# A change to a kernel

A Trainium2 kernel in raw Bass. Each change is traced through the code before it is run; then its result is given, and at the end why.

## The inputs

From the reference program:

~~~python
D_MODEL = 1024
BATCH = 1
SEQ = 256
DEPTH = 1
D_MIX = D_MODEL
ATTN_WIDTH = D_MIX // 2
N_DIFF_HEADS = 4
DIFF_HEAD_DIM = ATTN_WIDTH // (2 * N_DIFF_HEADS)
DIFF_V_DIM = 2 * DIFF_HEAD_DIM
ATTN_QK = N_DIFF_HEADS * 2 * DIFF_HEAD_DIM
POOL_WIDTH = D_MIX - ATTN_WIDTH
POOL_WINDOWS = (2, 4, 8, 16)
N_POOL_GROUPS = len(POOL_WINDOWS)
POOL_GROUP_DIM = POOL_WIDTH // N_POOL_GROUPS
D_IN_PROJ = 2 * ATTN_QK + ATTN_WIDTH + POOL_WIDTH
ROPE_THETA = 500000.0
ROPE_DIM = DIFF_HEAD_DIM // 4
Q_BLOCK = 128
N_EXPERTS = 32
TOP_K = 4
D_EXPERT = D_MODEL
SWIGLU_LIMIT = 7.0
SWIGLU_ALPHA = 1.702
MOE_BLOCK = 128
PLE_DIM = 256
EPS = 1e-6
N_Q_HEADS = 8
N_KV_HEADS = 2
GROUP = N_Q_HEADS // N_KV_HEADS
HEAD_DIM = 64
ROT_DIM = HEAD_DIM // 4
WINDOW = 128
ATTN_BLOCK = 128
ATTN_WIDTH_2 = N_Q_HEADS * HEAD_DIM
KV_WIDTH = N_KV_HEADS * HEAD_DIM
HGRN_HEADS = 4
HGRN_KEY_DIM = 128
HGRN_VAL_DIM = 128
HGRN_KEY_WIDTH = HGRN_HEADS * HGRN_KEY_DIM
HGRN_WIDTH = HGRN_HEADS * HGRN_VAL_DIM
def setup_inputs(seed=0):
    out = dict(first_inputs(seed))
    for name, value in second_inputs(seed + 1).items():
        if name != "x":
            out[name + "_2"] = value
    return out
def setup_inputs(seed=0):
    import zlib
    import numpy as np
    out = dict(_drawn_inputs(seed))
    spreads = {}
    factors = {'lam_k2': 5.372,
     'b_gate': 3.732,
     'b_up': 8.0,
     'b_down': 6.212,
     'ple_gate_norm': 6.747,
     'ple_post_norm': 5.24,
     'norm1_w_2': 4.134,
     'q_norm_w_2': 8.0,
     'k_norm_w_2': 7.299,
     'attn_sinks_2': 200.0,
     'hgrn_lower_bounds_2': 2.836,
     'hgrn_norm_w_2': 20.326,
     'b_router_group_2': 64.0,
     'b_router_expert_2': 64.0,
     'norm2_w_2': 8.0,
     'w_router_group_2': 3.638,
     'w_router_expert_2': 3.527,
     'w_gate_experts_2': 3.305,
     'w_up_experts_2': 3.115,
     'w_down_experts_2': 3.111}
    for name, (base, spread) in spreads.items():
        noise = np.random.default_rng([zlib.crc32(name.encode()), seed]).standard_normal(out[name].shape)
        drawn = base * np.exp(spread * noise) if base else spread * noise
        out[name] = __import__('jax').numpy.asarray(drawn.astype(out[name].dtype))
    for name, factor in factors.items():
        out[name] = (out[name] * factor).astype(out[name].dtype)
    return out
~~~

## The kernel

This version passes the check below. Parts that the changes do not touch are left out, as marked.

~~~python
import math
from contextlib import ExitStack
import numpy as np
import concourse.bass as bass
from concourse import mybir
from concourse.bass import ds
F32 = mybir.dt.float32
I32 = mybir.dt.int32
BF16 = mybir.dt.bfloat16
ALU = mybir.AluOpType
ACT = mybir.ActivationFunctionType
X = mybir.AxisListType.X
# ... lines 13 to 15 left out
D = 1024
DC = D // P
EPS = 1e-6
NEG = -1.0e30
E = 32
# ... lines 21 to 28 left out
LEVELS = 7
LAMBDA_INIT = 0.8 - 0.6 * math.exp(-0.3 * 0)
A_NORM, F_NORM, G_NORM, N1_NORM, N2_NORM = range(5)
NORM_NTH = (1, 5, 7, 8, 11)
QK_NTH, SUB_NTH, EMB_NTH, QK2_NTH, HG_NTH = (2, 3), 4, 6, 9, 10
BIAS_AT, EMB_AT, EXTRA_AT = 9, 13, 18
Q, K, U, V = range(4)
def two_blocks(nc, w, out):
    ctx = ExitStack()
    sems = {}
    def sem(name):
        if name not in sems:
            sems[name] = ctx.enter_context(nc.semaphore(name))
        return sems[name]
    def sb(name, shape, dt=F32):
        return ctx.enter_context(nc.sbuf_tensor(name, shape, dt))
    with ctx:
# ... lines 46 to 52 left out
        ps = ctx.enter_context(nc.psum_tensor("ps", [P, 8, 512], F32))
# ... lines 54 to 85 left out
        def bank(k):
            return ps[:, k, :]
# ... lines 88 to 106 left out
        wrt = moe[:, 0:256].rearrange("p (c e) -> p c e", c=DC)
        wrt2 = Z[:, 0, 4096:4608].rearrange("p (c e) -> p c e", c=DC)
# ... lines 109 to 122 left out
        one_hot = moe[:, 1256:1384].rearrange("p (a s) -> p a s", a=TT)
        gated = moe[:, 1384:1640].rearrange("p (a n) -> p a n", a=TT)
        back = moe[:, 1640:1896]
        picked = moe[:, 1896:2408]
# ... lines 127 to 130 left out
        rows = (xT_flat[:, 1024:1536], moe[:, 3432:3688])
# ... lines 132 to 136 left out
        X_PE = {name: n + 1 for n, name in enumerate(("gathered", "turned", "gate", "up", "hid", "down", "back"))}
        X_DVE = {name: n + 1 for n, name in enumerate(("one_hot", "picked", "min", "clip", "prod", "hidden", "gated"))}
        X_ACT = {name: n + 1 for n, name in enumerate(("rows", "sigmoid", "hid", "y"))}
# ... lines 140 to 145 left out
        front += [(w["w_out"][0].rearrange("(c p) n -> p c n", p=P)[:, :, 512 * k:512 * (k + 1)], DC, 512) for k in range(2)]
# ... lines 147 to 150 left out
        def chunks(name, lo, n):
            return w[name][0].rearrange("(c p) n -> p c n", p=P)[:, :, lo:lo + n], DC, n
# ... lines 153 to 170 left out
        QUAD, TRIPLE = 4, 3
        ROUND = (QUAD, TRIPLE)
# ... lines 173 to 190 left out
                    pieces += [v[:, 0:SLOT], v[:, SLOT:2 * SLOT]]
                v = src(DOWNS[0], "a (j p c) n -> p j (a c n)", j=2)
                pieces += [v[:, 0, :], v[:, 1, :]]
            else:
                pieces = [src(GATES[1], "a (p c) n -> p (a c n)"), src(UPS[1], "a (p c) n -> p (a c n)"),
                          src(DOWNS[1], "a (p j) n -> p (a j n)")]
            return [(i, place(k, u, i), piece) for i, piece in enumerate(pieces)]
# ... lines 198 to 208 stand in the diff
            return p * len(steps) + last
        def done_by(q, who, step):
            return sem(f"m_{who}_{step}" if q[0] == "m" else q + who)
        def after(eng, k, q, who, step, p):
            eng.wait_ge(done_by(q, who, step), count(k, q, who, step, p))
        def stage(eng, k, q, n, name):
            used = sem(f"used{k + 1}" if q[0] == "m" else f"over_used{k}")
            eng.wait_ge(used, n * PER[k] + (LAST[k][name] + 1))
# ... lines 217 to 239 left out
        totals, at = [fg], 0
        for level in range(LEVELS - 1):
            n = T * 4 >> (level + 1)
            totals.append(hq[:, at:at + n])
            at += n
# ... lines 245 to 248 left out
        def _(sp):
# ... lines 250 to 276 left out
            def fill_first():
# ... lines 278 to 287 left out
                        sp.wait_ge(sem("used1"), i - 1)
# ... lines 289 to 293 left out
                        sp.wait_ge(sem("used1"), p * 6 + (i - 7))
# ... lines 295 to 297 left out
                with sp.Fori(1, E // QUAD) as n:
                    for u in range(QUAD):
                        fill_listed(n * QUAD + u, u)
            def fill_second():
                for u in range(TRIPLE):
                    for i, home, src in expert_loads(1, u, u):
                        if home < SLOTS:
                            sp.wait_ge(sem("dense2"), last_use[home])
# ... lines 306 to 308 left out
                def fill_expert(e, at, freed_by):
                    for i, home, src in expert_loads(1, e, at, lambda k, at, i: second_place(3 * at + i)[0]):
# ... lines 311 to 314 left out
                        if at == E - 1 and i > 0:
# ... lines 316 to 341 left out
            for i, ((src, c, n), _) in enumerate(middle):
                s = i % SLOTS
                if i < SLOTS:
                    sp.wait_ge(sem("used1"), last_in_first[s] + 1)
                else:
                    sp.wait_ge(sem("dense2"), middle[i - SLOTS][1])
# ... lines 348 to 445 left out
        def _(act):
# ... lines 447 to 492 left out
            for a in range(TT):
                act.wait_ge(sem("qk_turned"), 2 * a + 1)
                act.copy(qkT[:, 0:4, a * P:(a + 1) * P],
                         bank(4 + 2 * a).rearrange("p (g t) -> p g t", g=4)).then_inc(sem("q_copied"), 1)
            act.wait_ge(sem("pooled"), 1)
            for g in range(2):
                act.copy(poolT[:, 2 * g:2 * g + 2, :], bank(2 + g).rearrange("p (g t) -> p g t", g=2)).then_inc(sem("pool_copied"), 1)
# ... lines 500 to 511 left out
            for a in range(TT):
                act.wait_ge(sem("mix_turned"), a + 1)
                act.copy(xT[:, 4:8, a * P:(a + 1) * P],
                         bank(2 + a).rearrange("p (g t) -> p g t", g=4)).then_inc(sem("mix_copied_act"), 1)
            act.wait_ge(sem("w_turned"), 2)
            act.copy(wT[:, 4:8, :], bank(7).rearrange("p (g q) -> p g q", g=4)).then_inc(sem("w_copied_act"), 1)
# ... lines 518 to 520 left out
            act.copy(xT[:, 0:4, P:2 * P], bank(7).rearrange("p (g t) -> p g t", g=4)).then_inc(sem("mix_copied_act"), 1)
            def experts(k, ready):
                norm((F_NORM, N2_NORM)[k], ready)
                act.wait_ge(sem("partial"), k + 1)
                act.copy(parts[k], bank(4)[:, 0:T]).then_inc(sem("partial_copied"), 1)
# ... lines 526 to 534 left out
                if k == 0:
                    act.wait_ge(sem("gates_turned"), 1)
                    act.copy(gates_T, bank(7)[0:E, 0:T]).then_inc(sem("gates_copied"), 1)
                def sigmoid(q, p, n):
                    if k == 0:
                        after(act, k, q, "dve", "gate_min", p)
                        act.activation(act_t, act_g, ACT.Sigmoid, scale=1.702).then_inc(done_by(q, "act", "sigmoid"), 1)
                    else:
                        stage(act, k, q, n, "gate_up")
                        act.activation(act_t2, bank(4)[:, 0:P], ACT.Sigmoid).then_inc(done_by(q, "act", "sigmoid"), 1)
                def leave_back(q, p):
                    after(act, k, q, "pe", "back", p)
                    act.copy(back, bank(7)[:, 0:T]).then_inc(done_by(q, "act", "back"), 1)
                def leave_hid(q, p):
                    after(act, k, q, "pe", "hid", p)
                    lo, n = ((T, T), (0, P))[k]
                    act.copy(hid[:, lo:lo + n], bank(7)[:, T:T + n]).then_inc(done_by(q, "act", "hid"), 1)
                def leave_y(q, p, n):
                    stage(act, k, q, n, "down")
                    act.copy(y[:, 0:(512, 256)[k]], bank((7, 5)[k])[:, 0:(512, 256)[k]]).then_inc(done_by(q, "act", "y"), 1)
                def leave_rows(q, p):
                    after(act, k, q, "pe", "gathered", p)
                    act.copy(rows[k], bank(6)[:, 0:(512, 256)[k]]).then_inc(done_by(q, "act", "rows"), 1)
                q = f"m{k}_"
                leave_rows(q, 0)
                if k == 0:
                    def chained(p):
                        sigmoid(q, p, p)
                        leave_back(q, p)
                        leave_rows(q, p + 1)
                        leave_hid(q, p)
                        leave_y(q, p, p)
                    with act.Fori(0, EMB_AT) as p:
                        chained(p)
                    act.wait_ge(sem("p_turned"), 1)
                    act.copy(pT, bank(5).rearrange("p (c t) -> p c t", c=2)).then_inc(sem("p_copied"), 1)
# ... lines 571 to 576 left out
                    with act.Fori(EMB_AT, EXTRA_AT) as p:
                        chained(p)
                    p = EXTRA_AT
                    act.wait_ge(sem("x_pe"), X_PE["gathered"])
                    act.copy(rows[0][:, 0:256], bank(6)[:, 0:256]).then_inc(sem("x_act"), 1)
                    sigmoid(q, p, p)
                    leave_back(q, p)
                    act.wait_ge(sem("x_dve"), X_DVE["min"])
                    act.activation(x_t, x_g, ACT.Sigmoid, scale=1.702).then_inc(sem("x_act"), 1)
                    leave_hid(q, p)
                    act.wait_ge(sem("x_pe"), X_PE["hid"])
                    act.copy(x_hid, bank(6)[:, 0:256]).then_inc(sem("x_act"), 1)
                    act.wait_ge(sem("x_pe"), X_PE["down"])
                    act.copy(y[:, 0:512], bank(7)).then_inc(done_by(q, "act", "y"), 1)
                    leave_rows(q, p + 1)
                    act.wait_ge(sem("used1"), 6 * p + 6)
                    act.copy(x_back, bank(5)[:, 256:512])
                    for t in range(4):
# ... lines 595 to 602 stand in the diff
                        leave_back(q, p)
                        leave_rows(q, p + 1)
                        leave_hid(q, p)
                        leave_y(q, p, p)
                    leave_back(q, E - 1)
                    sigmoid(q, E - 1, E - 1)
                    leave_hid(q, E - 1)
                    leave_y(q, E - 1, E - 1)
                act.wait_ge(sem("list"), k + 1)
                n = act.value_load(lst[0:1, 0:1], min_val=0, max_val=NLIST)
                if k == 1:
                    after(act, k, q, "pe", "scattered", E - 1)
                with act.If(n > 0):
                    with act.Fori(0, n) as p:
                        q = f"o{k}_"
                        leave_rows(q, p)
                        sigmoid(q, p, p)
                        leave_back(q, p)
                        leave_hid(q, p)
                        leave_y(q, p, p)
                        if k == 1:
                            after(act, k, q, "pe", "scattered", p)
                if k == 1:
                    for b in range(2, 4):
                        act.copy(h[:, :, T * b:T * (b + 1)], bank(b).rearrange("p (a n) -> p a n", a=TT)).then_inc(sem("d2_copied"), 1)
# ... lines 628 to 631 left out
            norm(G_NORM, lambda a: act.wait_ge(sem("moe_out"), 2 * a + 2))
            act.wait_ge(sem("rstd"), 2)
            def leave_gate(b):
                a, n = b // 2, b % 2
                act.wait_ge(sem("dense2"), b + 1)
# ... lines 637 to 641 left out
            def leave(i):
                act.wait_ge(sem("dense2"), 5 + i)
                b, a = bank(i % 2), i % 2
                by_row = rstd[:, a:a + 1]
                if i < 2:
                    ins = act.activation(Z[:, a, 0:512].rearrange("p (i j d) -> p j i d", i=4, j=2),
                                         b.rearrange("p (j i d) -> p j i d", j=2, i=4), ACT.Identity, scale=by_row)
                elif i < 4:
                    ins = act.activation(Z[:, a, 512:768], b[:, 0:256], ACT.Identity, scale=by_row)
                elif i < 12:
                    lo = 768 + 512 * ((i - 8) // 2)
                    ins = act.activation(Z[:, a, lo:lo + 512], b, ACT.Identity, scale=by_row)
                else:
                    lo = 1792 + 512 * ((i - 12) // 2)
                    ins = act.activation(Z[:, a, lo:lo + 512], b, ACT.Sigmoid, scale=by_row)
                ins.then_inc(sem("d2_copied"), 1)
            for i in range(4):
                leave(i)
# ... lines 660 to 667 left out
            for i in range(8, 12):
                leave(i)
# ... lines 670 to 678 left out
            for i in range(12, 18):
                leave(i)
            act.wait_ge(sem("g_silu"), 2)
            for i in range(18, 20):
                leave(i)
# ... lines 684 to 688 left out
            for b in (1, 3):
                act.wait_ge(sem("mix_turned"), 4 + b + 1)
                act.copy(xT[:, 4:8, (b // 2) * P:(b // 2 + 1) * P],
# ... lines 692 to 694 left out
        def _(dve):
# ... lines 696 to 701 left out
            def norm(k):
# ... lines 703 to 708 left out
                for b in range(4):
                    a, half = b // 2, b % 2
                    dve.wait_ge(sem("norm_turned"), 4 * k + b + 1)
                    tt(xT[:, 4 * half:4 * half + 4, a * P:(a + 1) * P], bank(b).rearrange("p (c t) -> p c t", c=4),
                       gcol[:, k, 4 * half:4 * half + 4, None].broadcast_to([P, 4, P]), ALU.mult)\
                        .then_inc(sem("norm_xT"), 1)
# ... lines 715 to 732 left out
            for b in range(4):
                a, half = b // 2, b % 2
                dve.wait_ge(sem("norm_turned"), b + 1)
                tt(xT[:, 4 * half:4 * half + 4, a * P:(a + 1) * P], bank(4 + b).rearrange("p (c t) -> p c t", c=4),
                   gcol[:, A_NORM, 4 * half:4 * half + 4, None].broadcast_to([P, 4, P]), ALU.mult)\
                    .then_inc(sem("norm_xT"), 1)
# ... lines 739 to 830 left out
            def residual(k, b):
# ... lines 832 to 834 left out
                else:
                    dve.wait_ge(sem("dense2"), 33 + b)
                v = h[:, a, 512 * n:512 * n + 512]
                tt(v, bank(((4, 5, 0, 1), (4, 5, 6, 7))[k][b]), v, ALU.add).then_inc(sem("residual"), 1)
            def leave_turned(k, b):
                n, a = b // 2, b % 2
                dve.wait_ge(sem("norm_turned"), 4 * (F_NORM, N2_NORM)[k] + b + 1)
                tt(hT[:, 4 * n:4 * n + 4, a * P:(a + 1) * P], bank(TURN_BANKS[k][b]).rearrange("p (c t) -> p c t", c=4),
                   gchunk[:, k, 4 * n:4 * n + 4, None].broadcast_to([P, 4, P]), ALU.mult).then_inc(sem("norm_xT"), 1)
            def experts(k):
# ... lines 845 to 908 left out
                def choose(q, r):
                    for a in range(TT):
                        ts(one_hot[:, a, 0:CAPS[k]], iota[:, 0:CAPS[k]], rank[:, a, ds(r, 1)], rstd[:, a:a + 1],
                           ALU.is_equal, ALU.mult)\
                            .then_inc(done_by(q, "dve", "one_hot"), 1)
                def choose_bias(q, e):
                    if k == 0:
                        dve.tensor_copy(pick_bias, sel[:, ds(e, 1)].broadcast_to([P, CAP])).then_inc(done_by(q, "dve", "bias"), 1)
                def gather(q, p):
# ... lines 918 to 920 left out
                    tt(picked[:, 0:DC * CAPS[k]].rearrange("p (c j s) -> p c j s", **by_chunk),
                       bank(6)[:, 0:DC * CAPS[k]].rearrange("p (c j s) -> p c j s", **by_chunk),
                       gcol[:, (F_NORM, N2_NORM)[k], :].rearrange("p (j c) -> p c j", **by_chunk)[:, :, :, None]
                       .broadcast_to([P, c, DC // c, CAPS[k]]), ALU.mult).then_inc(done_by(q, "dve", "picked"), 1)
                def gate(q, p, e, r):
                    for a in range(TT):
                        ts(gated[:, a].rearrange("p (j s) -> p j s", s=CAPS[k]),
                           iota[:, None, 0:CAPS[k]].broadcast_to([P, P // CAPS[k], CAPS[k]]), rank[:, a, ds(r, 1)],
                           gat[:, a, ds(e, 1)], ALU.is_equal, ALU.mult).then_inc(done_by(q, "dve", "gated"), 1)
                def activate(q, p, n, ready=None):
                    ready = ready or (lambda name: stage(dve, k, q, n, name))
                    if k == 0:
                        ready("gate")
                        ts(act_g, bank(4), 7.0, None, ALU.min).then_inc(done_by(q, "dve", "gate_min"), 1)
                        ready("up")
                        ts(act_h, bank(5), 7.0, -7.0, ALU.min, ALU.max).then_inc(done_by(q, "dve", "clip"), 1)
                        after(dve, k, q, "dve", "gate_min", p)
                        after(dve, k, q, "dve", "clip", p)
                        stt(out=act_h, in0=act_h, scalar=1.0, in1=act_g, op0=ALU.add, op1=ALU.mult)\
                            .then_inc(done_by(q, "dve", "prod"), 1)
                        after(dve, k, q, "dve", "prod", p)
                        after(dve, k, q, "act", "sigmoid", p)
                        tt(act_h, act_h, act_t, ALU.mult).then_inc(done_by(q, "dve", "hidden"), 1)
                    else:
                        after(dve, k, q, "act", "sigmoid", p)
                        tt(act_g2, act_t2, bank(4)[:, 0:P], ALU.mult).then_inc(done_by(q, "dve", "prod"), 1)
                        after(dve, k, q, "dve", "prod", p)
                        tt(act_h2, act_g2, bank(4)[:, P:2 * P], ALU.mult)\
                            .then_inc(done_by(q, "dve", "hidden"), 1)
                def leave(q, p):
                    if k == 0:
                        after(dve, k, q, "pe", "hid", p)
                        dve.tensor_copy(hid[:, 0:T], bank(5)[:, 0:T]).then_inc(done_by(q, "dve", "hid"), 1)
# ... lines 954 to 957 left out
                fits, start, before, first, below = (few[0:E, c:c + 1] for c in (18, 24 if k == 0 else 18, 25, 26, 27))
# ... lines 959 to 973 left out
                if k == 0:
                    step(dve.tensor_copy(few[0:E, 24:26], bank(7)[0:E, 400:402]))
                    dve.wait_ge(sem("listing_dve"), 1)
                    step(stt(out=first, in0=before, scalar=0.0, in1=fits, op0=ALU.is_equal, op1=ALU.mult))
                    step(ts(below, before, 1.0, None, ALU.min))
# ... lines 979 to 991 left out
                if k == 0:
# ... lines 993 to 995 left out
                    step(ts(own, found, -float(E - 1 - EXTRA_AT), float(E - 1 - EXTRA_AT), ALU.mult, ALU.add))
                    step(tt(own, own, chosen, ALU.add))
                    ts(rank_of, own, float(E - NO_RANK), found, ALU.add, ALU.mult)
                    step(ts(gap, own, -1.0, float(E - 1 - EXTRA_AT), ALU.mult, ALU.add))
# ... lines 1000 to 1003 left out
                    step(dve.tensor_copy(moved[:, EXTRA_AT:EXTRA_AT + 1], own))
# ... lines 1005 to 1013 left out
                if k == 0:
                    dve.wait_ge(sem("list"), 1)
                    def at(p):
                        return dve.value_load(lst[0:1, ds(p + ORDER, 1)], min_val=0, max_val=E - 1)
                    def chained(p):
                        own_e, next_e = at(p), at(p + 1)
                        gate(q, p, own_e, own_e)
                        choose(q, next_e)
                        activate(q, p, p)
                        choose_bias(q, next_e)
                        leave(q, p)
                        gather(q, p + 1)
                    def chained_with_extra(p):
                        def x_done(ins):
                            ins.then_inc(sem("x_dve"), 1)
                        own_e, next_e = at(p), at(p + 1)
                        r = dve.value_load(lst[0:1, RANK_OF_EXTRA:RANK_OF_EXTRA + 1], min_val=0, max_val=NO_RANK)
                        gate(q, p, own_e, own_e)
                        for a in range(TT):
                            ins = ts(one_hot[:, a, 0:CAP2], iota[:, 0:CAP2], rank[:, a, ds(r, 1)], rstd[:, a:a + 1],
                                     ALU.is_equal, ALU.mult)
                        x_done(ins)
                        dve.wait_ge(sem("x_pe"), X_PE["turned"])
# ... lines 1037 to 1042 left out
                        activate(q, p, p, lambda name: dve.wait_ge(sem("x_pe"), X_PE[name]))
                        dve.wait_ge(sem("used1"), 6 * p + 4)
                        x_done(ts(x_g, bank(6)[:, 0:256], 7.0, None, ALU.min))
                        x_done(ts(x_h, bank(6)[:, 256:512], 7.0, -7.0, ALU.min, ALU.max))
                        leave(q, p)
# ... lines 1048 to 1050 left out
                        dve.wait_ge(sem("x_act"), X_ACT["sigmoid"])
                        x_done(tt(x_h, x_h, x_t, ALU.mult))
                        choose_bias(q, next_e)
                        after(dve, 0, q, "pe", "back", p)
# ... lines 1055 to 1061 left out
                    with dve.Fori(0, EMB_AT) as p:
                        chained(p)
                    for a in range(TT):
                        dve.wait_ge(sem("emb_dense"), a + 1)
                        dve.tensor_copy(emb[a], ps[:, 4:6, :].rearrange("p b n -> p (b n)")).then_inc(sem("emb_copied"), 1)
                    dve.wait_ge(sem("emb_sumsq"), 2)
                    ts(qms[:, 0:2], qss[:, 0:2], 1.0 / D, EPS, ALU.mult, ALU.add).then_inc(sem("mean_sq"), 1)
                    dve.wait_ge(sem("root"), EMB_NTH)
                    step(dve.reciprocal(qrs[:, 0:2], qrt[:, 0:2]))
                    for a in range(TT):
                        ins = stt(out=emb[a], in0=emb[a], scalar=qrs[:, a:a + 1], in1=post, op0=ALU.mult, op1=ALU.mult)
                    step(ins)
# ... lines 1074 to 1082 stand in the diff
                        if ahead:
                            choose(q, p + 1)
                        activate(q, p, p)
                        if ahead:
                            gather(q, p + 1)
                    with dve.Fori(0, E - 1) as p:
                        chained(p)
                    chained(E - 1, False)
                n = dve.value_load(lst[0:1, 0:1], min_val=0, max_val=NLIST)
                after(dve, k, q, "pe", "scattered", E - 1)
                q = f"o{k}_"
                with dve.If(n > 0):
                    with dve.Fori(0, n) as p:
# ... lines 1096 to 1100 left out
                        gate(q, p, e, r)
                        activate(q, p, p)
                        leave(q, p)
                        after(dve, k, q, "pe", "scattered", p)
# ... lines 1105 to 1113 left out
            def leave_turned_2(k, b):
                a, n = b // 2, b % 2
                dve.wait_ge(sem("norm_turned"), 4 * k + b + 1)
                tt(xT[:, 4 * n:4 * n + 4, a * P:(a + 1) * P], bank(4 + b).rearrange("p (c t) -> p c t", c=4),
                   gchunk[:, k, 4 * n:4 * n + 4, None].broadcast_to([P, 4, P]), ALU.mult).then_inc(sem("norm_xT"), 1)
# ... lines 1119 to 1125 left out
            leave_turned_2(G_NORM, 0)
            leave_turned_2(G_NORM, 1)
            moe_sum(2)
            moe_sum(3)
            token_scale(G_NORM)
            leave_turned_2(G_NORM, 2)
            leave_turned_2(G_NORM, 3)
# ... lines 1133 to 1157 left out
            def scale_tokens(i):
                dve.wait_ge(sem("dense2"), 5 + i)
# ... lines 1160 to 1281 left out
            for b in range(4):
                a, n = b // 2, b % 2
                dve.wait_ge(sem("dense2"), 25 + b)
# ... lines 1285 to 1290 left out
            for b in range(4):
                a, n = b // 2, b % 2
                dve.wait_ge(sem("dense2"), 29 + b)
# ... lines 1294 to 1303 left out
        def _(pe):
# ... lines 1305 to 1312 left out
            def project_in(j):
                u, a = j // 2, j % 2
                pe.wait_ge(sem("norm_xT"), 2 * a + 2)
# ... lines 1316 to 1422 left out
            def experts(k):
# ... lines 1424 to 1426 left out
                for n in range(2):
                    pe.wait_ge(sem("norm_xT"), 4 * (F_NORM, N2_NORM)[k] + 2 * n + 2)
# ... lines 1429 to 1460 left out
                def gather_rows(q, p):
# ... lines 1462 to 1468 left out
                    last.then_inc(done_by(q, "pe", "gathered"), 1)
                def turn_rows(q, p):
# ... lines 1471 to 1474 left out
                    last.then_inc(done_by(q, "pe", "turned"), 1)
# ... lines 1476 to 1482 left out
                def gate_up_bias(q, p):
                    after(pe, k, q, "dve", "picked", p)
                    after(pe, k, q, "dve", "bias", p)
                    for i in range(2):
                        halves(bank(4 + i), pick_bias[:, :], lambda j: bias_gu[:, D * i + 512 * j:D * i + 512 * (j + 1)], True)
                def gate_up_slot(s, where, filled):
                    filled(s)
                    v = slot(where(s), 4, 1024)
                    for c in range(4):
                        last = halves(bank(4 + s // 2), picked[:, (2 * c + s % 2) * CAP:(2 * c + s % 2 + 1) * CAP],
                                      lambda j: v[:, c, 512 * j:512 * (j + 1)], False)
                    return last
                def gate_up(q, p, where, filled, freed, second_half=None, between=None):
                    if k == 0:
                        gate_up_bias(q, p)
                        for s in range(4):
                            if s == 2 and between:
                                between()
                            gate_up_slot(s, where, filled).then_inc(freed, 1)
                        return
                    after(pe, k, q, "dve", "picked", p)
                    for s in range(2):
# ... lines 1505 to 1508 left out
                        for c in range(DC):
                            if c == DC // 2 and second_half:
                                second_half(s)
                            chunk = 4 * (c % 2) + c // 2
                            for t in range(4):
                                last = pe.matmul(bank(4)[CAP2 * t:CAP2 * (t + 1), P * s:P * (s + 1)],
                                                 picked[:, chunk * CAP2:(chunk + 1) * CAP2], v[:, c, t:512:4],
                                                 start=c == 0, stop=True, skip_group_check=True)
                        last.then_inc(freed, 1)
                def back_turn(q, p):
                    after(pe, k, q, "dve", "gated", p)
                    for a in range(TT):
                        last = pe.transpose(bank(7)[:, a * P:(a + 1) * P], gated[:, a], ident[:, :])
                    last.then_inc(done_by(q, "pe", "back"), 1)
                def hid_turn(q, p):
                    after(pe, k, q, "dve", "hidden", p)
                    for c in range(HC[0] if k == 0 else 0):
                        dst = bank(5)[:, c * P:(c + 1) * P] if c < HC[k] - 2 else bank(7)[:, T + c % 2 * P:T + (c % 2 + 1) * P]
                        last = pe.transpose(dst, act_h[:, c:FF[k] // 2:HC[k]], ident[:, :])
                    if k == 1:
                        last = pe.transpose(bank(7)[:, T:T + P], act_h2, ident[:, :])
                    last.then_inc(done_by(q, "pe", "hid"), 1)
                def down(q, p, where, filled, freed, second_half=None):
                    after(pe, k, q, "act", "hid", p)
                    if k == 1:
                        filled(2)
                        v = slot(where(2), 4, 1024)
                        for j in range(4):
                            if j == 2 and second_half:
                                second_half(2)
                            for t in range(4):
                                last = pe.matmul(bank(5)[CAP2 * t:CAP2 * (t + 1), 0:T], hid[:, CAP2 * j:CAP2 * (j + 1)],
                                                 v[:, j, T * t:T * (t + 1)], start=j == 0, stop=True, skip_group_check=True)
                        last.then_inc(freed, 1)
                        return
                    after(pe, k, q, "dve", "hid", p)
                    for g in range(2):
                        down_slot(g, where, filled).then_inc(freed, 1)
                def down_slot(g, where, filled):
                    filled(4 + g)
                    v = slot(where(4 + g), 4, 1024)
# ... lines 1550 to 1553 left out
                def scatter(q, p):
                    after(pe, k, q, "act", "back", p)
                    after(pe, k, q, "act", "y", p)
                    if k == 0:
                        for a in range(TT):
                            for j in range(2):
                                last = pe.matmul(bank(2 * a + j), back[CAP * j:CAP * (j + 1), a * P:(a + 1) * P],
                                                 y[CAP * j:CAP * (j + 1), :], start=False, stop=True, skip_group_check=True)
                    else:
                        for i in range(2 * 4):
                            t, a = i % 4, i // 4
                            r = slice(CAP2 * t, CAP2 * (t + 1))
                            last = pe.matmul(bank(t)[:, 256 * a:256 * (a + 1)], back[r, a * P:(a + 1) * P],
                                             y[r, 0:T], start=False, stop=True, skip_group_check=True)
                    last.then_inc(done_by(q, "pe", "scattered"), 1)
                def rest(q, p, where, filled, freed):
                    after(pe, k, q, "act", "back", p)
                    hid_turn(q, p)
                    down(q, p, where, filled, freed)
                    scatter(q, p)
                def main(n, u):
                    def where(i):
                        return place(0, u, i)
                    def filled(i):
                        home, per_round = where(i), PER[0] * QUAD // len(HOME[0])
                        pe.wait_ge(full[home], n * (16 * per_round) + 16 * (earlier_uses(0, u, i) + 1 + FULL0[0][home]))
                    return where, filled, sem("used1")
                def main2(e, n=0):
                    def where(i):
                        return second_place(3 * e + i)[0]
                    def filled(i):
                        home, earlier = second_place(3 * e + i)
                        pe.wait_ge(full[home], n * 16 + 16 * (earlier + 1 + FULL0[1][home]))
                    return where, filled, sem("used2")
# ... lines 1588 to 1610 left out
                if k == 0:
                    def chained(p, n, u, prev):
                        gate_up(q, p, *main(n, u), between=None if prev is not None else list_rounds)
                        if prev is not None:
                            scatter(q, prev)
                        back_turn(q, p)
                        gather_rows(q, p + 1)
                        after(pe, k, q, "act", "back", p)
# ... lines 1619 to 1624 stand in the diff
                            cc = 4 * (s % 2) + c
                            chunk = 4 * (cc % 2) + cc // 2
                            for t in range(4):
                                last = pe.matmul(bank(6)[32 * t:32 * (t + 1), out:out + 256], x_picked[:, 32 * chunk:32 * (chunk + 1)],
                                                 v[:, c, t:1024:4], start=False, stop=True, skip_group_check=True)
                        return last
                    def x_bias(i):
# ... lines 1632 to 1634 left out
                    def chained_with_extra(p):
                        where, filled, freed = main(p // QUAD, p % QUAD)
                        pe.wait_ge(sem("x_dve"), X_DVE["one_hot"])
                        for a in range(TT):
                            for j in range(4):
                                last = pe.matmul(bank(6)[32 * j:32 * (j + 1), 0:256].rearrange("p (q c) -> p q c", c=2),
                                                 one_hot[:, a, 0:32], h[:, a, :].rearrange("p (q c) -> p q c", c=DC)[:, :, 2 * j:2 * (j + 1)],
                                                 start=a == 0, stop=a == TT - 1, skip_group_check=True)
                        last.then_inc(sem("x_pe"), 1)
                        gate_up_bias(q, p)
                        gate_up_slot(0, where, filled)
                        pe.wait_ge(sem("x_act"), X_ACT["rows"])
                        for c in range(2):
                            last = pe.transpose(bank(6)[:, c * P:(c + 1) * P], rows[0][:, c:256:2], ident[:, :])
                        last.then_inc(sem("x_pe"), 1)
                        gate_up_slot(1, where, filled).then_inc(sem("x_pe"), 1)
                        pe.wait_ge(sem("x_dve"), X_DVE["picked"])
                        x_bias(0)
                        x_gate_up(0).then_inc(freed, 1)
                        x_gate_up(1).then_inc(freed, 1)
                        gate_up_slot(2, where, filled)
                        x_bias(1)
                        x_gate_up(2).then_inc(freed, 1)
                        gate_up_slot(3, where, filled).then_inc(sem("x_pe"), 1)
                        x_gate_up(3).then_inc(freed, 1)
                        scatter(q, p - 1)
                        back_turn(q, p)
                        after(pe, k, q, "act", "back", p)
                        hid_turn(q, p)
                        after(pe, k, q, "act", "hid", p)
                        after(pe, k, q, "dve", "hid", p)
                        down_slot(0, where, filled)
# ... lines 1667 to 1670 left out
                        down_slot(1, where, filled).then_inc(sem("x_pe"), 1)
# ... lines 1672 to 1677 left out
                        for g in range(2):
                            v = slot(where(4 + g), 4, 1024)
# ... lines 1680 to 1683 left out
                            last.then_inc(freed, 1)
                            if g == 0:
                                turn_rows(q, p + 1)
                        scatter(q, p)
                        pe.wait_ge(sem("x_act"), X_ACT["y"])
                        gate_up(q, p + 1, *main((p + 1) // QUAD, (p + 1) % QUAD))
# ... lines 1690 to 1693 left out
                        back_turn(q, p + 1)
                        gather_rows(q, p + 2)
                        after(pe, k, q, "act", "back", p + 1)
                        hid_turn(q, p + 1)
                        turn_rows(q, p + 2)
                        down(q, p + 1, *main((p + 1) // QUAD, (p + 1) % QUAD))
                    def four(n):
                        for u in range(1, QUAD):
                            chained(n * QUAD + u, n, u, n * QUAD + (u - 1))
                        chained(n * QUAD + QUAD, n + 1, 0, n * QUAD + (QUAD - 1))
                    chained(0, 0, 0, None)
                    with pe.Fori(0, (BIAS_AT - 1) // QUAD) as n:
# ... lines 1706 to 1711 left out
                    with pe.Fori((BIAS_AT - 1) // QUAD, (EMB_AT - 1) // QUAD) as n:
# ... lines 1713 to 1722 left out
                        for n in range(2):
                            for c in range(2):
                                last = pe.matmul(bank(4 + n), pT[:, c, a * P:(a + 1) * P], w_p[:, c, 512 * n:512 * (n + 1)],
                                                 start=c == 0, stop=c == 1)
                        last.then_inc(sem("emb_dense"), 1)
                    pe.wait_ge(sem("emb_copied"), 2)
                    with pe.Fori((EMB_AT - 1) // QUAD, (EXTRA_AT - 2) // QUAD) as n:
# ... lines 1730 to 1739 stand in the diff
                        if prev is not None:
                            scatter(q, prev)
                        back_turn(q, p)
                        gather_rows(q, p + 1)
                        after(pe, k, q, "act", "back", p)
                        hid_turn(q, p)
                        turn_rows(q, p + 1)
                        down(q, p, *weights)
                    for p in range(4):
                        chained(p, p - 1 if p else None, *main2(p))
                    with pe.Fori(0, (E - 5) // TRIPLE) as n:
                        for u in range(4, 4 + TRIPLE):
                            chained(n * TRIPLE + u, n * TRIPLE + (u - 1), *main2(u, n))
                    where, whole, freed = main2(E - 1)
# ... lines 1754 to 1761 left out
                    scatter(q, E - 2)
                    back_turn(q, E - 1)
                    gate_up(q, E - 1, where, first_half, freed, second_half)
                    after(pe, k, q, "act", "back", E - 1)
                    hid_turn(q, E - 1)
                    down(q, E - 1, where, first_half, freed, second_half)
                    scatter(q, E - 1)
# ... lines 1769 to 1771 left out
                with pe.If(n > 0):
                    with pe.Fori(0, n) as p:
                        def filled(s):
                            pe.wait_ge(sem(f"over_full{k}_{s}"), 16 * (p + 1))
                        freed = sem(f"over_used{k}")
                        def where(i):
# ... lines 1778 to 1780 left out
                        gate_up(q, p, where, filled, freed)
                        back_turn(q, p)
                        rest(q, p, where, filled, freed)
            experts(0)
            def dense(dst, lhs, rhs, nc_):
                for c in range(nc_):
                    last = pe.matmul(dst, lhs(c), rhs(c), start=c == 0, stop=c == nc_ - 1)
                return last
            def tile(a):
                return lambda c: xT[:, c, a * P:(a + 1) * P]
            def turn_half(k, b, who):
                a, n = b // 2, b % 2
                pe.wait_ge(sem(who), b + 1)
                for i in range(4):
                    last = pe.transpose(bank(4 + b)[:, i * P:(i + 1) * P], h[:, a, 512 * n + i * P:512 * n + (i + 1) * P], ident[:, :])
# ... lines 1796 to 1805 stand in the diff
            turn_half(G_NORM, 2, "moe_out")
            turn_half(G_NORM, 3, "moe_out")
            ple_gate(1)
            ple_gate(2)
            pe.wait_ge(sem("norm_xT"), 4 * G_NORM + 4)
            turn_half(N1_NORM, 0, "embedded")
            turn_half(N1_NORM, 1, "embedded")
            ple_gate(3)
# ... lines 1814 to 1817 left out
            def project(i, between=None):
                m, a = 2 + i // 2, i % 2
                pe.wait_ge(sem("norm_xT"), 4 * N1_NORM + (2 if i == 0 else 4))
# ... lines 1821 to 1825 left out
                v = slot(m % SLOTS, DC, n)
                if i in (4, 5, 6, 7):
                    for x in range(2):
                        lo = (2 * a + x) * P
                        last = dense(bank(i % 2)[:, x * T:(x + 1) * T], lambda c: v[:, c, lo:lo + P],
                                     lambda c: xT[:, c, :], DC)
                else:
                    for c in range(DC):
                        if c == DC // 2 and between:
                            between()
                        last = pe.matmul(bank(i % 2)[:, 0:n], tile(a)(c), v[:, c, :], start=c == 0, stop=c == DC - 1)
                last.then_inc(sem("dense2"), 1)
# ... lines 1838 to 1885 left out
            def products(k):
# ... lines 1887 to 1889 left out
                rows = P if k < LEVELS - 1 else size
                for n in range(4):
                    for a in range(TT):
                        g = n * TT + a
                        last = pe.matmul(bank(2 + k % 2)[0:rows, g * 64:(g + 1) * 64].rearrange("p (b j) -> p b j", j=size),
                                         tokens(k_e, n, a)[:, 0:rows], split(tokens(q_e, n, a), size)[:, :, 1, :],
# ... lines 1896 to 1959 left out
            for b in range(4):
                a, n = b // 2, b % 2
                dense(bank(b), lambda c: Z[:, a, c * P:(c + 1) * P], lambda c: v_a[:, c, 512 * n:512 * (n + 1)], 4)\
                    .then_inc(sem("dense2"), 1)
# ... lines 1964 to 1970 left out
            for b in range(4):
                a, n = b // 2, b % 2
                dense(bank((6, 7, 4, 5)[b]), lambda c: Z[:, a, 768 + c * P:768 + (c + 1) * P],
                      lambda c: v_h[:, c, 512 * n:512 * (n + 1)], 4).then_inc(sem("dense2"), 1)
# ... lines 1975 to 1979 left out
            for b in range(4):
# ... lines 1981 to 1983 left out
                dense(bank(4 + b), tile(a), lambda c: v[:, c, :], DC).then_inc(sem("dense2"), 1)
# ... lines 1985 to 2008 left out
~~~

## The check

Each version is built for the chip and then run in the instruction-level simulator with its race detector on. The run must end, and the outputs must be finite and agree with the reference within bounds. A version can fail by a data race, a semaphore race, a deadlock, NaN or inf, wrong values, a read of memory that it has not written, or a refusal by the build. The simulator fills memory that was never written with NaN and refuses most reads of bytes that still belong to an earlier tile.

## Change 1, to the kernel above

~~~diff
--- before.py
+++ after.py
@@ -198,11 +198,10 @@
         LAST = ({"gate": 1, "up": 3, "down": 5}, {"gate_up": 1, "down": 2})
         NEXT = (["one_hot", "one_hot", "bias", "picked"], ["one_hot", "one_hot", "picked"])
         OWN = (["gated", "gated", "gate_min", "clip", "prod", "hidden", "hid"], ["gated", "gated", "prod", "hidden"])
-        AHEAD = ("one_hot", "picked", "rows", "gathered", "turned")
         STEPS = {"act": ["rows", "sigmoid", "back", "hid", "y"], "pe": ["gathered", "turned", "back", "hid", "scattered"]}
         def count(k, q, who, step, p):
             if q[0] == "m":
-                before = 0 if k == 0 else E + 1 if step in AHEAD else E
+                before = 0 if k == 0 else E
                 return (2 if step in ("one_hot", "gated") else 1) * (p + 1 + before)
             steps = STEPS[who] if who != "dve" else NEXT[k] + OWN[k]
             last = len(steps) - steps[::-1].index(step)
@@ -595,8 +594,13 @@
                         r, c = 64 * (t // 2), 256 * (t % 2)
                         last = act.copy(x_y[r:r + 32, c:c + 256], bank(5)[32 * t:32 * (t + 1), 0:256])
                     last.then_inc(sem("x_act"), 1)
-                    with act.Fori(EXTRA_AT + 1, E) as p:
+                    with act.Fori(EXTRA_AT + 1, E - 1) as p:
                         chained(p)
+                    leave_back(q, E - 1)
+                    sigmoid(q, E - 1, E - 1)
+                    leave_hid(q, E - 1)
+                    stage(act, k, q, E - 1, "down")
+                    act.copy(y[:, 0:256], bank(7)[:, 0:256]).then_inc(done_by(q, "act", "y"), 1)
                 else:
                     with act.Fori(0, E - 1) as p:
                         sigmoid(q, p, p)
@@ -1074,9 +1078,14 @@
                     with dve.Fori(EMB_AT, EXTRA_AT) as p:
                         chained(p)
                     chained_with_extra(EXTRA_AT)
-                    with dve.Fori(EXTRA_AT + 1, E) as p:
+                    with dve.Fori(EXTRA_AT + 1, E - 1) as p:
                         chained(p)
-                    after(dve, k, q, "dve", "picked", E)
+                    last_e = at(E - 1)
+                    gate(q, E - 1, last_e, last_e)
+                    activate(q, E - 1, E - 1)
+                    leave(q, E - 1)
+                    stage(dve, k, q, E - 1, "down")
+                    dve.tensor_copy(y[:, 256:512], bank(7)[:, 256:512]).then_inc(sem("last_y_dve"), 1)
                 else:
                     def chained(p, ahead=True):
                         gate(q, p, p, p)
@@ -1619,6 +1628,18 @@
                         hid_turn(q, p)
                         turn_rows(q, p + 1)
                         down(q, p, *main(n, u))
+                    def last_expert(where, filled, freed):
+                        p = E - 1
+                        gate_up_bias(q, p)
+                        for s in range(4):
+                            if s == 3:
+                                scatter(q, p - 1)
+                                back_turn(q, p)
+                            gate_up_slot(s, where, filled).then_inc(freed, 1)
+                        hid_turn(q, p)
+                        down(q, p, where, filled, freed)
+                        pe.wait_ge(sem("last_y_dve"), 1)
+                        scatter(q, p)
                     def x_gate_up(s):
                         v, out = slot(place(0, EXTRA_AT % QUAD, s), 4, 1024), 256 * (s // 2)
                         for c in range(4):
@@ -1730,10 +1751,12 @@
                         four(n)
                     chained(EXTRA_AT - 1, (EXTRA_AT - 1) // QUAD, (EXTRA_AT - 1) % QUAD, EXTRA_AT - 2)
                     chained_with_extra(EXTRA_AT)
-                    with pe.Fori((EXTRA_AT + 2) // QUAD, E // QUAD) as n:
+                    with pe.Fori((EXTRA_AT + 2) // QUAD, E // QUAD - 1) as n:
                         for u in range(QUAD):
                             chained(n * QUAD + u, n, u, n * QUAD + (u - 1))
-                    scatter(q, E - 1)
+                    for u in range(QUAD - 1):
+                        chained(E - QUAD + u, E // QUAD - 1, u, E - QUAD + u - 1)
+                    last_expert(*main(E // QUAD - 1, QUAD - 1))
                 else:
                     def chained(p, prev, *weights):
                         gate_up(q, p, *weights, between=None if prev is not None else list_rounds)
@@ -1796,10 +1819,13 @@
                 last.then_inc(sem("norm_turned"), 1)
             def ple_gate(b):
                 a, n = b // 2, b % 2
-                pe.wait_ge(sem("norm_xT"), 4 * G_NORM + 2 * a + 2)
                 pe.wait_ge(*middle_full(n))
                 v = slot(n, DC, 512)
-                dense(bank(b), tile(a), lambda c: v[:, c, :], DC).then_inc(sem("dense2"), 1)
+                for c in range(DC):
+                    if c % 4 == 0:
+                        pe.wait_ge(sem("norm_xT"), 4 * G_NORM + 2 * a + c // 4 + 1)
+                    last = pe.matmul(bank(b), tile(a)(c), v[:, c, :], start=c == 0, stop=c == DC - 1)
+                last.then_inc(sem("dense2"), 1)
             turn_half(G_NORM, 0, "moe_out")
             turn_half(G_NORM, 1, "moe_out")
             ple_gate(0)
~~~

### Trace

1. The hunks, in order.
- H1: `AHEAD` goes; `before` is `E` for every step of k = 1. It touches the `m_{who}_{step}` wait values.
- H2 (ACT, k = 0): the loop ends at `E - 1`. Expert 31 runs `leave_back`, `sigmoid`, `leave_hid`, then copies `bank(7)[:, 0:256]` to `y[:, 0:256]`. There is no `leave_rows(q, 32)`.
- H3 (DVE, k = 0): the loop ends at `E - 1`. Expert 31 runs `gate`, `activate`, `leave`, then copies `bank(7)[:, 256:512]` to `y[:, 256:512]` and increments the new `last_y_dve`. `after(dve, k, q, "dve", "picked", E)` goes.
- H4 (PE): new `last_expert`, touching banks 4, 5, 7 and 0 to 3, `used1` and `last_y_dve`.
- H5 (PE): the last quad is peeled into `chained` 28, 29, 30 and `last_expert`.
- H6 (PE): the `norm_xT` wait in `ple_gate` is split in two.

2. H1, counts of the look-ahead steps. Does k = 0 now leave each at E? `leave_rows` runs for p = 0, then for p + 1 in the chained trips 0..30, which gives rows 0..31, 32 increments. PE `gather_rows` and `turn_rows` reach p + 1 = 31 in `chained(30)`, and `last_expert` calls neither. DVE `gather(q, p + 1)` stops at 31 and `choose` at `at(31)`. All five stand at 32 (64 for `one_hot`). The first k = 1 wait is 0 + 1 + 32 = 33, met by the first k = 1 increment. The counts agree.

3. The `bias` step. `choose_bias` in `chained(30)` serves expert 31, and `gate_up_bias(q, 31)` waits for count 32. Only the increment for p = 32 disappears, and `choose_bias` does nothing at k = 1.

4. H5, loop bounds. `(EXTRA_AT + 2) // QUAD` is 5 and the new end is 7, so n = 5, 6 cover p = 20..27. The peeled calls give p = 28, 29, 30 with n = 7, u = 0..2 and prev = 27, 28, 29. `last_expert` takes `main(7, 3)`, and 7·4 + 3 = 31. Its `scatter(q, 30)` and `scatter(q, 31)` finish the series, so `scattered` reaches 32.

5. `used1` values. `main` returns `used1` as `freed`. `6 * p + 6` in the passing code fixes `PER[0]` = 6. Expert 31 increments four times in the slot loop (187..190) and twice in `down` (191, 192). "gate" waits for 186 + 2 = 188, "up" for 190, and "down" for 186 + 6 = 192. All three are reached.

6. Is there a cycle in the new order? The PE runs bias, slots 0 to 2, `scatter(30)`, `back_turn(31)`, slot 3.
- `scatter(30)` needs ACT `back` 31 and `y` 31 from ACT's trip 30, which depend on nothing later on the PE than `down(30)`.
- `back_turn(31)` needs `gated` 64, which DVE gives in `gate(q, 31, ...)` before `activate`.
- ACT `leave_back(31)` needs `back` 32. `sigmoid(31)` needs `gate_min` 32, which needs `used1` 188.
- `hid_turn` needs `hidden` 32, which needs `used1` 190 and the sigmoid.
- `down` needs both `hid` copies. `last_y_dve` needs 192.

Every wait points backwards, so no deadlock follows.

7. Bank 7 around `back_turn(31)`. It writes `bank(7)[:, 0:256]`, last read by `leave_y(30)`. `scatter(q, 30)` waits `after(pe, k, q, "act", "y", 30)` just before it, which orders the write. The SBUF `back` is rewritten by `leave_back(31)` after PE `back` 32. That transpose follows the `scatter(30)` matmuls that read `back`, and the Trainium skill, "PSUM — Partial Sum Buffer", states that matmuls start and complete in program order.

8. A wait that went. `chained` has `after(pe, k, q, "act", "back", p)` before `hid_turn`, and `last_expert` lacks it. Can `hid_turn(31)` write `bank(7)[:, T:...]` while ACT still reads `bank(7)[:, 0:T]`? `hid_turn` waits for `hidden` 32, which waits for ACT `sigmoid` 32, and H2 places the sigmoid after `leave_back(q, E - 1)` on the same queue. The link is ACT queue order, with the increment attached to the later instruction. The passing k = 1 tail keeps the explicit wait, so this place is weaker than before and stays a possible finding, not a certain one.

9. The two new copies out of bank 7. `leave_y` at k = 0 reads `bank(7)[:, 0:512]` after "down", so `down_slot` leaves y in bank 7. The new lines are:
- ACT: `stage(act, k, q, E - 1, "down")`, then `act.copy(y[:, 0:256], bank(7)[:, 0:256])`.
- DVE: `stage(dve, k, q, E - 1, "down")`, then `dve.tensor_copy(y[:, 256:512], bank(7)[:, 256:512])`.

Both wait for `used1` ≥ 192, the same increment. Does anything order the two? ACT does not wait on `last_y_dve`. DVE does not wait on `m_act_y` before its copy. Its earlier ACT wait, `sigmoid` 32, comes before ACT's copy. `bank(7)` is `ps[:, 7, :]`, 512 fp32, one 2 KiB bank, and both operands span all 128 partitions, so all four quadrants are shared. The Trainium skill, "PSUM — Partial Sum Buffer", states that two engines on one bank and quadrant collide, a ScalarE read with a VectorE read included and with disjoint columns too, and that colliding readers mostly get wrong data. The passing code splits `hid` across banks 5 (DVE) and 7 (ACT). This split stays in one bank. Two reads released by one increment with no order between them form a PSUM bank conflict.

10. Writes into `y`. ACT writes columns 0:256 and DVE writes 256:512, which are disjoint. The previous reader, `scatter(30)`, precedes the matmul that raises `used1` to 192. `scatter(31)` waits on `last_y_dve` 1 and on ACT `y` 32, so both halves are written before the read. A PSUM-to-SBUF copy is legal on DVE.

11. H6, `ple_gate`. `G_NORM` = 2. For a = 0 the waits are 9 at c = 0 and 10 at c = 4; for a = 1 they are 11 and 12. `leave_turned_2(G_NORM, b)` writes `xT[:, 4n:4n+4, a*P:(a+1)*P]` with a = b // 2 and n = b % 2, in the order 0, 1, 2, 3. The old wait of 8 + 2a + 2 fixes the base at 8, so b raises 9 + b, and chunk c needs b = 2a + c // 4. The values match. The matmuls write banks 0 to 3 while DVE reads banks 4 + b. `moe_sum` is left out, so whether it still reads bank 0 or 1 at that point cannot be traced. `turn_half(G_NORM, 1, "moe_out")` still precedes `ple_gate(0)`.

12. The removed `after(dve, k, q, "dve", "picked", E)` covered `gather(q, 32)`, which no longer exists. The last `picked` write (31) is awaited by `gate_up_bias(q, 31)`. Keeping the wait would have hung at 33.

13. Weighing. Counts, loop bounds and wait chains close, so no hang or semaphore race is expected. Step 8 is a possible bank 7 conflict resting on ACT queue order. Step 9 is unordered on every schedule: ACT and DVE read bank 7 on the same quadrants after the same `used1` value of 192. The forecast is a failure by a PSUM bank conflict at expert 31 of the first block.

Verdict before the run: it fails with a data race (chance of passing: 10 in 100).

### Result

The version failed with a data race.

~~~text
PsumBankConflict: PSUM bank conflict (core 0): Activation READ(ps) and the earlier DVE READ(ps) both use PSUM bank 7, partitions 0-31, and nothing orders them: the earlier instruction is DVE instruction #513 and engine Activation is only synchronized with DVE instructions through #512.
Prior Instruction I-2103 : DVE TensorCopy wait:S[used1]>=192 out=[dt.float32@Z_set+8040:[[9728, 128], [1, 256]]] in=[dt.float32@ps_set+3840:[[4096, 128], [1, 256]]]  update:S[last_y_dve]++1
Current Instruction I-1058 : ACT TensorCopy wait:S[used1]>=192 out=[dt.float32@Z_set+7784:[[9728, 128], [1, 256]]] in=[dt.float32@ps_set+3584:[[4096, 128], [1, 256]]]  update:S[m_act_y]++1
~~~

## Trying a fix

Step 9 found this fault: I-2103 is the DVE copy from `ps_set+3840`, I-1058 the ACT copy from `ps_set+3584`, both in bank 7 and both released by `used1` >= 192. DVE's copy is #513, and ACT knows DVE only through #512. A repair must order the two reads.

~~~diff
--- before.py
+++ after.py
@@ -1086,4 +1086,5 @@
                     leave(q, E - 1)
                     stage(dve, k, q, E - 1, "down")
+                    after(dve, k, q, "act", "y", E - 1)
                     dve.tensor_copy(y[:, 256:512], bank(7)[:, 256:512]).then_inc(sem("last_y_dve"), 1)
                 else:
~~~

DVE now waits for `m_act_y` 32, which ACT's own copy of `y` raises, so the two reads of bank 7 follow one another. ACT's copy needs only `used1` 192, so no cycle arises, and the next `m_act_y` increment comes later on the same ACT queue. `scatter` still waits for both halves. The remaining risk is a second fault after this point, such as the left-out `moe_sum` against the split wait in `ple_gate`. Chance of passing: 86 in 100.

The patched version passed the check.

The run confirms that DVE's wait on ACT's `y` count removes the conflict without a deadlock; the patched version was not run on a chip. The patch cures the fault and keeps both copies, but gives up their overlap. "A repair must order the two reads" is too narrow: different banks or quadrants, or a single reader, would also do. The check passes hunks H1 to H6 together and proves none alone. The printed code shows no second place to mend.

## Why change 1 failed

The rule that decides the case comes from the Trainium skill, "PSUM — Partial Sum Buffer": two engines on one bank and quadrant at once collide, read against read and disjoint columns included. In the kernel before the change, `leave_y` at k = 0 had ACT alone read y from bank 7. A chip would be harmed too: by that page overlapping readers raise `PSUM_COLLISION` and mostly get wrong data, and both copies start from one increment (not run on a chip).

The trace in hindsight. Step 9 decided it. Step 8's doubt, the missing `after(pe, k, q, "act", "back", p)` before `hid_turn` in `last_expert`, remains in the patched version, so the checker accepts the chain through ACT `sigmoid`; that settles nothing about the chip. Steps 5 and 9 inferred `PER[0]` = 6 and the bank of `down_slot` from printed waits and copies, since the lines that set them are left out; the message confirms 192 and that both copies read bank 7, but does not show what `down_slot` writes. Step 2's `gather_rows` and `turn_rows` counts and step 11's `moe_sum` also rested on left-out lines; the patched version keeps those changes and passes.

To carry over. When a change splits a PSUM evacuation between ScalarE and VectorE, check that the two parts lie in different banks or quadrants, or that waits, direct or through another engine, put one read after the other. Disjoint columns and a shared wait on the matmul do not order them.
